# A change to a kernel

A Trainium2 kernel in raw Bass. Each change is traced through the code before it is run; then its result is given, and at the end why.

## The inputs

From the reference program:

~~~python
D_MODEL = 1024
BATCH = 1
SEQ = 512
DEPTH = 1
DEC_BATCH = 8
DEC_SEQ = 8
PAST_LEN = 256
PAGE_SIZE = 128
N_HEADS = 8
N_KV = 2
GROUP = N_HEADS // N_KV
HEAD_DIM = 64
ATTN_W = N_HEADS * HEAD_DIM
KV_W = N_KV * HEAD_DIM
CMP_LEN = 32
CMP_STRIDE = 16
SEL_LEN = 64
N_SEL = 8
WINDOW = 512
Q_BLOCK = 128
FORCE_BONUS = 1000.0
CONV_CH = D_MODEL // 2
CONV_WIDTH = 31
D_FF = 2816
FFN_CONV_WIDTH = 3
IN_W = ATTN_W + 6 * KV_W + 3 * N_HEADS + 2 * CONV_CH + 2 * D_MODEL
EPS = 1e-6
NEG = -1e30
TINY = 1e-30
kernel_name = "nsa_conformer_gated_hybrid_step"
~~~

The reference program's inputs, by name, type and shape:

~~~text
x_prompt: float32 [1, 512, 1024]
x_sample: float32 [8, 8, 1024]
cache_kv: float32 [1, 20, 128, 4, 2, 64]
state_kv_win: float32 [1, 8, 256, 2, 2, 64]
state_conv: float32 [1, 8, 30, 512]
state_ffn: float32 [1, 8, 2, 5632]
page_table: int32 [8, 2]
norm_mix_pre: float32 [1, 1024]
norm_mix_post: float32 [1, 1024]
norm_ffn_pre: float32 [1, 1024]
norm_ffn_post: float32 [1, 1024]
w_in: float32 [1, 1024, 4376]
w_phi_k: float32 [1, 2048, 64]
b_phi_k: float32 [1, 64]
w_phi_v: float32 [1, 2048, 64]
b_phi_v: float32 [1, 64]
w_attn_out: float32 [1, 512, 1024]
conv_w: float32 [1, 31, 512]
conv_b: float32 [1, 512]
conv_ln_g: float32 [1, 512]
conv_ln_b: float32 [1, 512]
w_conv_out: float32 [1, 512, 1024]
w_out: float32 [1, 1024, 1024]
w_up: float32 [1, 1024, 5632]
ffn_conv_w: float32 [1, 3, 5632]
ffn_conv_b: float32 [1, 5632]
w_down: float32 [1, 2816, 1024]
~~~

## The kernel

This version passes the check below. Parts that the changes do not touch are left out, as marked.

~~~python
from contextlib import ExitStack
import concourse.bass as bass
from concourse import mybir
F32 = mybir.dt.float32
F32R = mybir.dt.float32r
BF16 = mybir.dt.bfloat16
I32 = mybir.dt.int32
ALU = mybir.AluOpType
ACT = mybir.ActivationFunctionType
AX = mybir.AxisListType
P = 128
D = 1024
KT = D // P
SEQ = 512
DB, DT = 8, 8
NS = DB * DT
NT = SEQ + NS
TT = 5
HALF = NT // 2
PAST = 256
PAGE = 128
NPG = DB * PAST // PAGE
HEADS, KVH, G, HD = 8, 2, 4, 64
CL, CS = 32, 16
NCP = (SEQ - CL) // CS + 1
NCS = (PAST + DT - CL) // CS + 1
CC_T = SEQ + DB * PAST
NCALL = (CC_T - CL) // CS + 1
CH = 512
CT = CH // P
CW = 31
HIST = CW - 1
SB_S = HIST + DT
EXT = HIST + SEQ + DB * SB_S
FF = 2816
FT = FF // P
FW = 3
UEXT = 2 + SEQ + DB * (2 + DT)
CEXT = UEXT - 2
EPS = 1e-6
NEG = -1e30
TINY = 1e-30
OFF_KV = 512
OFF_GATE = OFF_KV + 6 * 128
OFF_GLU = OFF_GATE + 24
OFF_MRG = OFF_GLU + 2 * CH
IN_W = OFF_MRG + 2 * D
ROWS = [P] * 4 + [NS]
P_FW = 0
P_CW = P_FW + FW * 2 * FT
P_FB = P_CW + CW * CT
P_CB = P_FB + 2 * FT
P_GPRE = P_CB + CT
P_GFFN = P_GPRE + KT
P_LNG = P_GFFN + KT
P_LNB = P_LNG + CT
P_ALL = P_LNB + CT
S_GLU = 0
S_KV = S_GLU + 2 * CT
S_Q = S_KV + 6
S_GATE = S_Q + 4
S_G1 = S_GATE + 1
S_G0 = S_G1 + KT
S_MRG = S_G0 + KT
S_OUT = S_MRG + KT
S_UP = S_OUT + KT
S_DOWN = S_UP + 2 * FT
S_END = S_DOWN + FT
KV_SLOT = (2, 3, 0, 4, 1, 5)
S_CMP_K = S_KV + 1
S_CST = S_KV + 5
S_CMP_V = S_Q + 1
S_TOK = S_Q
S_GTOK = S_G1 + 1
S_GSEL = S_G1 + 3
S_VC = S_G1 + 5
LN_MEAN, LN_XC, LN_SQ, LN_VAR, LN_TAKE = (13, 29), (14, 30), (15, 31), (45, 47), (46, 48)
SEQ_GROUPS = [(0, 3), (3, 3), (6, 2)]
AHEAD = 1
def slot_dmas(s):
    if S_Q <= s < S_GATE:
        return 2
    if S_MRG <= s < S_OUT:
        return 3
    return 1
def raw_value(s):
    return 16 * sum(slot_dmas(x) for x in range(s % 2, s + 1, 2))
UNITS = [(4 + hf, 0, g, c) for hf in range(2) for c in (0, 1, 2) for g in range(KVH)]
UNITS += [(i, r, g, c) for i in (3, 2, 1, 0) for r in range(G) for c in (1, 2) for g in range(KVH)]
NU = len(UNITS)
NPAIR = NU // 2
LAST = [max(n for n, u in enumerate(UNITS) if u[0] == q) for q in range(6)]
LN_ADD = (4, 6, 8, 36, 38, 40)
LN_ROOT, LN_NORM, LN_SWISH = NU, NU, NU + 6
FIRST = [min(n for n, u in enumerate(UNITS) if u[0] == q) for q in range(6)]
def tap_plan():
    plan, done = [], [0, 0, 0]
    for s in range(S_G0):
        new = list(done)
        for _ in range(4):
            ready = [c for c in range(3) if s >= 2 * (c + 1) and new[c] < CW]
            if ready:
                new[min(ready, key=lambda c: new[c])] += 1
        plan.append([(c, done[c], new[c]) for c in range(3)])
        done = new
    assert done == [CW] * 3
    return plan
TAPS = tap_plan()
def place(q):
    return 5 - q if q < 4 else q - 4
FILL = [(2, 2)] * 6 + [(1, 1)] * 16 + [(2, 1), (2, 1), (2, 0)] * 2 + [(2, 2)] * 10 + [(4, 4), (2, 2), (2, 2)]
def fill_at(p, place):
    x = sum(a + b for a, b in FILL[:p])
    return (x, x + FILL[p][0]) if place == 0 else (x + FILL[p][0], x + sum(FILL[p]))
FILL_END = [min(p for p in range(len(FILL)) if fill_at(p, 1)[1] >= 8 * (j + 1)) for j in range(2 * KT)]
assert sum(a + b for a, b in FILL) == 16 * KT and len(FILL) == NPAIR + 3
assert all(fill_at(p, 1)[1] == 8 * (j + 1) for j, p in enumerate(FILL_END))
def width(n):
    q, _, _, c = UNITS[n]
    return (q + 1) * P if q < 4 else (DB * NCS if c == 0 else PAST + NS)
def build_layer(nc, x_prompt, x_sample, cache_kv, state_kv_win, state_conv, state_ffn, page_table,
# ... lines 122 to 127 left out
    with ctx:
        base = (nc.sbuf_base + 63) // 32 * 32
        def at(name, shape, dt, col):
            return nc.alloc_sbuf_tensor_at(name, shape, dt, offset=base + 4 * col)
        A = 0
        B = A + 2 * KT * NT
        C = B + 6 * 1024
        DD = C + 4 * NT
        E = DD + 6 * NT
        FV = E + TT * 768
        GK = FV + NPG * P
        H = GK + 2 * DB * PAST
        I = H + NPG * P
        J = I + 4096 + 2 * CC_T + 2 * 768
        K = J + CT * EXT + CT * NT + 8
# ... lines 143 to 149 left out
        qT = at("qT", [P, G, NT], F32, C)
# ... lines 151 to 173 left out
        sc = at("sc", [P, HEADS, NCP], F32, I + 9728)
# ... lines 175 to 213 left out
        used = [K]
        def small(name, shape, dt=F32):
            cols = 1
            for d in shape[1:]:
                cols *= d
            if dt == BF16:
                cols = (cols + 1) // 2
            t = at(name, shape, dt, used[0])
            used[0] += (cols + 7) // 8 * 8
            return t
# ... lines 224 to 230 left out
        rsel = small("rsel", [P, G])
        cneg = small("cneg", [P, 4, NCP])
        c01 = small("c01", [P, 4, NCP])
        mean_w = small("mean_w", [P, P])
        par = small("par", [P, P_ALL])
        bphi = small("bphi", [P, 2])
        ss = small("ss", [P, TT])
        ssh = small("ssh", [P, 2, TT])
        rstd = small("rstd", [P, TT])
        nmax = small("nmax", [P, NU])
        esum = small("esum", [P, NU])
        rinv = small("rinv", [P, NU])
        gtok = small("gtok", [P, TT, 24])
        gsel4 = small("gsel4", [P, 2, 6, G])
        gsel = small("gsel", [P, 2, 6])
        kcmp = small("kcmp", [P, NCP + DB * NCS])
        vcmpT = small("vcmpT", [P, NCP + DB * NCS])
        vcp = small("vcp", [NCP, P])
        vcs = small("vcs", [DB * NCS, P])
        qs = small("qs", [P, 2, P])
        cmax = small("cmax", [P, HEADS])
        csum = small("csum", [P, HEADS])
        cgate = small("cgate", [P, HEADS])
        ptab = small("ptab", [1, NPG], I32)
        pT3 = at("pT3", [P, 512], F32, used[0])
        sfT = small("sfT", [P, 2 * FT, 2 * DB])
        pT_at = [pT[:, 0, :], pT[:, 1, :], pT[:, 2, :], pT3[:, :]]
        assert base + 4 * used[0] <= nc.sbuf_usable_end, (base + 4 * used[0], nc.sbuf_usable_end)
        ps = ctx.enter_context(nc.psum_tensor("ps", [P, 8, 512], F32))
        pf = ps[:, :, :].rearrange("p b n -> p (b n)")
        LO = 512 - HALF
        def pair(q, a=0, b=NT, m=P):
            return pf[0:m, 1024 * q + LO + a:1024 * q + LO + b]
        def sem(name):
            return ctx.enter_context(nc.semaphore(name))
        raw_in = [sem("raw_in0"), sem("raw_in1")]
        hi_done = sem("hi_done")
        lo_done = sem("lo_done")
        slot_used = sem("slot_used")
        par_in = sem("par_in")
        scv_in = sem("scv_in")
        x_in = [sem(f"x_in{i}") for i in range(TT)]
        ptab_in = sem("ptab_in")
        bphi_in = sem("bphi_in")
        page_in = [sem("page_in0"), sem("page_in1")]
        phi_in = sem("phi_in")
        pool_init = sem("pool_init")
        const_ok = sem("const_ok")
        par_t = sem("par_t")
        par_ok = sem("par_ok")
# ... lines 281 to 301 left out
        q_ok = sem("q_ok")
        gt_ok = sem("gt_ok")
        mid_t = sem("mid_t")
        gtok_ok = sem("gtok_ok")
        g1_ok = sem("g1_ok")
        g0_full = sem("g0_full")
        g0_ev = sem("g0_ev")
        ktok_t = sem("ktok_t")
        ktok_ok = sem("ktok_ok")
        cst_t = sem("cst_t")
        cst_ok = sem("cst_ok")
        cst_out = sem("cst_out")
        kv_out = sem("kv_out")
        win_out = sem("win_out")
        cmp_mm = sem("cmp_mm")
        cmp_part = sem("cmp_part")
        cmp_sum = sem("cmp_sum")
        cmp_ok = sem("cmp_ok")
        vc_t = sem("vc_t")
        vc_ok = sem("vc_ok")
        rsel_ok = sem("rsel_ok")
        gsel_mm = sem("gsel_mm")
        gsel_ok = sem("gsel_ok")
        qs_ok = sem("qs_ok")
        s_full = sem("s_full")
        nmax_ok = sem("nmax_ok")
        exp_ok = sem("exp_ok")
        rinv_ok = sem("rinv_ok")
        scaled = sem("scaled")
        pt_full = sem("pt_full")
        pt_part = sem("pt_part")
        pt_ok = sem("pt_ok")
        pt_odd = sem("pt_odd")
        pt_half = sem("pt_half")
        pv_done = sem("pv_done")
        cs_half = sem("cs_half")
        cs_full = sem("cs_full")
        cs_step = sem("cs_step")
        ce_in = sem("ce_in")
        ce_ok = sem("ce_ok")
        pc_ok = sem("pc_ok")
        pct_full = sem("pct_full")
        pct_ok = sem("pct_ok")
        oh_ok = sem("oh_ok")
        ol_ok = sem("ol_ok")
        ln_mean = sem("ln_mean")
        ln_sum = sem("ln_sum")
        ln_xc = sem("ln_xc")
        ln_sq = sem("ln_sq")
        ln_var = sem("ln_var")
        ln_step = sem("ln_step")
        ln_rs = sem("ln_rs")
        ln_xn = sem("ln_xn")
        silu_ok = sem("silu_ok")
# ... lines 356 to 422 left out
        def out_w(st):
            if st < 2:
                b = (S_OUT + st) % 2
                return wh[:, b, :], wl[:, b, :]
            if st < 4:
                return wo1[:, st - 2, 0, :], wo1[:, st - 2, 1, :]
            if st < 6:
                return wo2[:, st - 4, 0, :], wo2[:, st - 4, 1, :]
            return wo3[:, st - 6, :], wo3[:, 2, :] if st == 6 else wo4[:, :]
        def out_ps(i):
            q = 1024 * (i if i < 4 else 2)
            return pf[0:ROWS[i], q:q + D]
        def z2_ps(i):
            q = 1024 * (0, 1, 3, 1, 3)[i]
            return pf[:, q:q + KT * ROWS[i]].rearrange("p (k t) -> p k t", t=ROWS[i])
        def z2_piece(n):
            i, a, b, h, c0 = ((0, 0, P, 0, 0), (1, 0, P, 0, P), (2, 0, 32, 0, 2 * P), (2, 32, P, 1, 0),
                              (3, 0, P, 1, 96), (4, 0, NS, 1, 96 + P))[n]
            return i, z2_ps(i)[:, :, a:b], z2[:, h, 0, :, c0:c0 + b - a], z2[:, h, 1, :, c0:c0 + b - a]
        def tap(c, l, part):
            w = par[:, P_CW + l * CT + c:P_CW + l * CT + c + 1]
            if part == 0:
                return w, ext[:, c, l:l + SEQ], yc[:, c, 0:SEQ]
            return (w, ext[:, c, HIST + SEQ:EXT].rearrange("p (b t) -> p b t", t=SB_S)[:, :, l:l + DT],
                    yc[:, c, SEQ:NT].rearrange("p (b t) -> p b t", t=DT))
# ... lines 448 to 453 left out
            def ring_free(s):
                sp.wait_ge(hi_done, s - 1)
                sp.wait_ge(lo_done, s - 1)
            def col_tile(s, v, c0, n=P):
                if s >= 2:
                    ring_free(s)
                dst = rawk[:, s % 2] if n == P else raw[:, s % 2, 0:KT * n].rearrange("p (k n) -> p k n", n=n)
                sp.dma_start(dst, v[:, :, c0:c0 + n]).then_inc(raw_in[s % 2], 16)
# ... lines 462 to 510 left out
        def _(pool):
            pool.sem_inc(h_mul, AHEAD)
            pool.dma_start(ptab[:, :], page_table.rearrange("b j -> (b j)").unsqueeze(0)).then_inc(ptab_in, 16)
            init = [0]
            def fill(t, v):
                pool.wait_ge(pool_init, init[0])
                nc.gpsimd.memset(t, v).then_inc(pool_init, 1)
                init[0] += 1
            def select(t, op, fillv, b0, pattern, cm):
                pool.wait_ge(pool_init, init[0])
                nc.gpsimd.affine_select(out=t, in_=t, compare_op=op, fill=fillv, base=b0, pattern=pattern,
                                        channel_multiplier=cm).then_inc(pool_init, 1)
                init[0] += 1
            fill(ident[:, :], 0.0)
            select(ident[:, :], ALU.not_equal, 1.0, 0, [[-1, P]], 1)
            pool.wait_ge(pool_init, init[0])
            nc.gpsimd.tensor_copy(identb[:, :], ident[:, :]).then_inc(const_ok, 1)
            pool.wait_ge(ptab_in, 16)
            def load_page(n):
                if n >= 2:
                    pool.wait_ge(past_t, n - 1)
                    pool.wait_ge(vcopy, 2 * (n - 1))
                pg = pool.value_load(ptab[0:1, n:n + 1], min_val=0, max_val=cache_kv.shape[1] - 1)
                pool.dma_start(page[:, n % 2, 0:512], cache_v[bass.ds(pg, 1)].rearrange("a t n -> (a t) n"))\
                    .then_inc(page_in[n % 2], 16)
                pool.dma_start(page[:, n % 2, 512:768], swin_v[n]).then_inc(page_in[n % 2], 16)
            load_page(0)
            load_page(1)
            fill(causal[:, :], 0.0)
            select(causal[:, :], ALU.is_ge, NEG, 0, [[-1, P]], 1)
            fill(rowsel[:, :, :], 1.0)
            for g in range(KVH):
                select(rowsel[g * HD:(g + 1) * HD, :, :].rearrange("k h p -> k (h p)"), ALU.is_equal, 0.0, 0,
                       [[-DT, DB], [0, G], [-1, DT]], 1)
            fill(newmask[:, :], 0.0)
            for g in range(KVH):
                rows = slice(g * HD, (g + 1) * HD)
                select(newmask[rows, :], ALU.is_ge, NEG, 0, [[-1, NS]], 1)
                select(newmask[rows, :], ALU.is_ge, NEG, DT - 1, [[DT, DB], [0, DT]], -1)
            fill(cmpmask[:, :], 0.0)
            for g in range(KVH):
                rows = slice(g * HD, (g + 1) * HD)
                select(cmpmask[rows, :], ALU.is_ge, NEG, 0, [[-DT, DB], [0, NCS]], 1)
                select(cmpmask[rows, :], ALU.is_ge, NEG, DT - 1, [[DT, DB], [0, NCS]], -1)
            fill(rselT[:, :], 1.0)
            select(rselT[:, :], ALU.is_equal, 0.0, 0, [[0, 4], [-1, G], [0, DT]], 1)
            fill(cneg[:, :, :], 0.0)
            select(cneg[:, :, :], ALU.is_ge, NEG, 1 - CL, [[P, 4], [-CS, NCP]], 1)
            fill(c01[:, :, :], 1.0)
            select(c01[:, :, :], ALU.is_ge, 0.0, 1 - CL, [[P, 4], [-CS, NCP]], 1)
            pool.wait_ge(pool_init, init[0])
            nc.gpsimd.memset(mean_w[:, :], 1.0 / CH).then_inc(const_ok, 1)
            for j, w in enumerate((w_phi_k, w_phi_v)):
                v = w[0].rearrange("(f t h) e -> h f t e", f=2, h=HD)
                for g in range(KVH):
                    for f in range(2):
                        pool.dma_start(phi[g * HD:(g + 1) * HD, j, :, f ^ g, :], v[:, f]).then_inc(phi_in, 16)
            for g in range(KVH):
                for q, b in enumerate((b_phi_k, b_phi_v)):
                    pool.dma_start(bphi[g * HD:(g + 1) * HD, q:q + 1], b[0].unsqueeze(1)).then_inc(bphi_in, 16)
            for n in range(NPG):
                pool.wait_ge(page_in[n % 2], 32 * (n // 2 + 1))
                nc.gpsimd.tensor_copy(vsel[:, n, :], page[:, n % 2, 384:512]).then_inc(vcopy, 1)
                nc.gpsimd.tensor_copy(vwin[:, n, :], page[:, n % 2, 640:768]).then_inc(vcopy, 1)
                if n + 2 < NPG:
                    load_page(n + 2)
            pool.dma_start(wins_v[:, 0:PAST, :], state_kv_win[0].rearrange("b t a g h -> b t (a g h)"))\
                .then_inc(win_out, 16)
            for j in range(2):
# ... lines 580 to 582 left out
            for l in range(1, CW):
                pool.wait_ge(conv_prod, 2 * (l + 1))
                if l > 1:
                    pool.wait_ge(conv_3, l - 1)
                nc.gpsimd.tensor_tensor(yc[:, CT - 1, :], yc[:, CT - 1, :], cprod[:, l % 3, :], ALU.add)\
                    .then_inc(conv_3, 1)
            pool.wait_ge(gsel_ok, 1)
            for n, (q, r, g, c) in enumerate(UNITS):
# ... lines 591 to 595 left out
                if n in LN_ADD:
# ... lines 597 to 607 left out
                    nc.gpsimd.tensor_tensor(lnv[:, :], src[:, 0, :] if j % 3 == 0 else lnv[:, :], src[:, j % 3 + 1, :],
                                            ALU.add).then_inc(ln_sum, 1)
            pool.wait_ge(c_step, 2 * CT)
            pool.wait_ge(m_attn, 1)
# ... lines 612 to 646 left out
        def _(act):
# ... lines 648 to 658 left out
            def hi(s):
                act.wait_ge(raw_in[s % 2], raw_value(s))
                if s >= 2:
                    act.wait_ge(slot_used, s - 1)
                n = KT * 24 if s == S_GATE else 1024
                nc.scalar.copy(wh[:, s % 2, 0:n], raw[:, s % 2, 0:n]).then_inc(hi_done, 1)
            for t in range(TT + 1):
                if t < TT:
# ... lines 667 to 679 left out
            act.wait_ge(par_ok, 2)
            act.wait_ge(sq_done, TT)
            for k in range(KT):
                act.wait_ge(z_full, k + 1)
                nc.scalar.activation(zh[:, k, :], pf[:, 1024 * (k % 4):1024 * (k % 4) + NT], ACT.Copy,
                                     scale=par[:, P_GPRE + k:P_GPRE + k + 1]).then_inc(zhi_ok, 1)
            def cmp_bias(j):
                dst = (kcmp, vcmpT)[j]
                act.wait_ge(cmp_sum, 2 * (j + 1))
                for g in range(KVH):
                    rows = slice(g * HD, (g + 1) * HD)
                    nc.scalar.activation(dst[rows, 0:NCP], ps[rows, 4 + g, 0:NCP], ACT.Identity,
                                         bias=bphi[rows, j:j + 1]).then_inc(cmp_ok, 1)
                    c0, nb = SEQ // CS, PAST // CS
                    nc.scalar.activation(
                        dst[rows, NCP:].rearrange("p (b n) -> p b n", n=NCS),
                        ps[rows, 4 + g, c0:c0 + DB * nb].rearrange("p (b n) -> p b n", b=DB)[:, :, 0:NCS],
                        ACT.Identity, bias=bphi[rows, j:j + 1]).then_inc(cmp_ok, 1)
            def cmp_halves(j):
                act.wait_ge(cmp_mm, 2 * (j + 1))
                if j == 0:
                    act.wait_ge(vcopy, 2 * NPG)
                else:
                    act.wait_ge(cst_out, 16 * (1 + DB))
                for g in range(KVH):
                    nc.scalar.copy(ctmp[:, g, :], ps[:, 4 + g, 0:CC_T // CS]).then_inc(cmp_part, 1)
            def state_rows_out():
                act.wait_ge(vcopy, 2 * NPG)
                act.wait_ge(cst_t, 1)
                nc.scalar.copy(cst[96:96 + HIST, 2, :], ps[0:HIST, 5, :]).then_inc(cst_ok, 1)
                for q, (_, nb) in enumerate(SEQ_GROUPS):
                    act.wait_ge(cst_t, q + 2)
                    nc.scalar.copy(cst[0:nb * SB_S, q, :], ps[0:nb * SB_S, (6, 7, 4)[q], :]).then_inc(cst_ok, 1)
                act.wait_ge(cst_ok, 4)
                act.dma_start(conv_prompt[0, 0], cst[96:96 + HIST, 2, :]).then_inc(cst_out, 16)
                for b in range(DB):
                    r0 = (b % 3) * SB_S + DT
                    act.dma_start(conv_sample[0, b], cst[r0:r0 + HIST, b // 3, :]).then_inc(cst_out, 16)
            def kv_rows(i):
                act.wait_ge(ktok_t, i + 1)
                b0 = 6 * 512
                nc.scalar.copy(ktok[0:ROWS[i], i, :], pf[0:ROWS[i], b0:b0 + 768]).then_inc(ktok_ok, 1)
            def kv_rows_out(i):
                act.wait_ge(ktok_ok, i + 1)
                act.dma_start(kvp_v[i * P:(i + 1) * P, :], ktok[:, i, 0:512]).then_inc(kv_out, 16)
                act.dma_start(winp_v[i * P:(i + 1) * P, :], ktok[:, i, 512:768]).then_inc(kv_out, 16)
# ... lines 726 to 742 left out
            def cmp_exp(i):
                act.wait_ge(ce_in, i + 1)
                if i >= 1:
                    act.wait_ge(pc_ok, i)
                nc.scalar.activation(se[:, :, :], sc[:, :, :], ACT.Exp).then_inc(ce_ok, 1)
            def past(n):
                act.wait_ge(past_t, n + 1)
                bk = 4 + n % 4
                a0 = (SEQ + n * P) // CS
                for j in range(2):
                    nc.scalar.copy(cc[:, j, :, a0:a0 + P // CS],
                                          ps[:, bk, j * P:(j + 1) * P].rearrange("p (a s) -> p s a", s=CS))\
                        .then_inc(past_ev, 1)
                nc.scalar.copy(kpast[:, :, n * P:(n + 1) * P],
                                      ps[:, bk, 256:512].rearrange("p (j t) -> p j t", j=2)).then_inc(past_ev, 1)
            for s in range(S_G0):
# ... lines 759 to 767 left out
                elif s < S_Q:
                    nc.scalar.copy(kvT[:, KV_SLOT[s - S_KV], :], pair(e % 2)).then_inc(kv_ok, 1)
                elif s < S_GATE:
                    nc.scalar.mul(qT[:, s - S_Q, :], pair(e % 2), HD ** -0.5).then_inc(q_ok, 1)
                elif s == S_GATE:
                    act.wait_ge(ktok_t, TT)
# ... lines 774 to 797 left out
                if s == S_GATE:
                    act.wait_ge(q_ok, G)
                    nc.scalar.copy(qs[:, :, :].rearrange("p h (b r t) -> p (h b) r t", r=G, t=DT),
                                   qT[:, :, SEQ:NT].rearrange("p r (b t) -> p b r t", t=DT)).then_inc(qs_ok, 1)
                if s == S_GTOK:
                    act.wait_ge(mid_t, 1)
                    nc.scalar.copy(gtok[:, 0:4, :], ps[:, 5, 0:96].rearrange("p (i c) -> p i c", c=24))\
                        .then_inc(gtok_ok, 1)
                    nc.scalar.copy(gtok[0:NS, 4, :], ps[0:NS, 5, 96:120]).then_inc(gtok_ok, 1)
                if s == S_VC:
                    act.wait_ge(vc_t, 1)
                    nc.scalar.copy(vcp[:, :], ps[0:NCP, 6, 256:256 + P]).then_inc(vc_ok, 1)
                    nc.scalar.copy(vcs[:, :], ps[0:DB * NCS, 6, 384:384 + P]).then_inc(vc_ok, 1)
            def gate_out(j):
                t = j // 2
# ... lines 813 to 820 left out
                else:
                    act.wait_ge(pv_done, LAST[5] + 1)
                nc.scalar.copy(g0_at[t][:, (j % 2) * HALF:(j % 2 + 1) * HALF], ps[:, 3, 0:HALF]).then_inc(g0_ev, 1)
            act.wait_ge(cst_out, 16 * (1 + DB))
            act.wait_ge(conv_3, CW - 1)
            for n in range(NU + 7):
# ... lines 827 to 833 left out
                if 0 <= m < NU and m % 2:
# ... lines 835 to 838 left out
                    if q < 4:
                        nc.scalar.copy(pT_at[m % 4][:, 0:width(m)], ps[:, 4 + m % 2, 0:width(m)]).then_inc(pt_odd, 1)
                    elif c == 0:
                        nc.scalar.copy(pT_at[m % 4][0:DB * NCS, 0:P], ps[0:DB * NCS, 4 + m % 2, 0:P])\
                            .then_inc(pt_odd, 1)
                    else:
                        nc.scalar.copy(pT_at[m % 4][:, 0:PAST], ps[:, 4 + m % 2, 0:PAST]).then_inc(pt_half, 1)
                        nc.scalar.copy(pT_at[m % 4][0:NS, PAST:PAST + P], ps[0:NS, 4 + m % 2, PAST:PAST + P])\
                            .then_inc(pt_odd, 1)
# ... lines 848 to 890 left out
            def gate_0(m):
                if m >= 2:
                    act.wait_ge(m_sum, m - 1)
                nc.scalar.activation(ms[:, m % 2, 0, :], g0_at[m], ACT.Sigmoid).then_inc(m_sig, 1)
# ... lines 895 to 901 left out
            for st in range(2, 8):
                s = S_OUT + st
                act.wait_ge(raw_in[s % 2], raw_value(s))
                act.wait_ge(slot_used, S_MRG)
                nc.scalar.copy(out_w(st)[0], raw[:, s % 2, :]).then_inc(hi_done, 1)
            def square(i, half, s_end, junk_i, done):
                if half == 1:
                    act.wait_ge(d_tile, i + 1)
                else:
                    act.wait_ge(slot_used, s_end)
                m = ROWS[i]
                nc.scalar.activation(junk_i[0:m], ps[0:m, (half * TT + i) % 8, :], ACT.Square,
                                     accum_out=ssh[0:m, half, i:i + 1]).then_inc(done, 1)
            def square_out(i):
                act.wait_ge(o_tile, i + 1)
                m = ROWS[i]
                nc.scalar.activation(hb[0:m, i, :], out_ps(i), ACT.Square, accum_out=ss[0:m, i:i + 1]).then_inc(o_sq, 1)
            def root_out(i):
                act.wait_ge(rs2_step, 2 * i + 2)
                m = ROWS[i]
                nc.scalar.activation(rstd[0:m, i:i + 1], ss[0:m, i:i + 1], ACT.Sqrt).then_inc(rs2, 1)
            def square_x1(i):
                act.wait_ge(x1_ok, i + 1)
                m = ROWS[i]
                nc.scalar.activation(hb[0:m, i, :], x1[0:m, i, :], ACT.Square,
                                     accum_out=ss[0:m, i:i + 1]).then_inc(sq3, 1)
            def root_x1(i):
                act.wait_ge(rs3_step, 2 * i + 2)
                m = ROWS[i]
                nc.scalar.activation(rstd[0:m, i:i + 1], ss[0:m, i:i + 1], ACT.Sqrt).then_inc(rs3, 1)
            def z2_high(n):
                i, src, high, _ = z2_piece(n)
                act.wait_ge(z2_full, i + 1)
                if n < 3:
                    act.wait_ge(slot_used, S_OUT + 4)
                else:
                    act.wait_ge(o_tile, TT)
                if n == 3:
                    act.wait_ge(z2_ok, 3)
                nc.scalar.copy(high, src).then_inc(z2_hi, 1)
            for t in range(6):
                if t < 3:
# ... lines 944 to 966 left out
            with act.Fori(0, FT) as i:
                for j in range(2):
                    b = (S_UP + j) % 2
                    act.wait_ge(raw_in[b], 16 * i + raw_value(S_UP + j + 2))
                    act.wait_ge(slot_used, 2 * i + (S_UP + j + 1))
                    nc.scalar.copy(wh[:, b, :], raw[:, b, :]).then_inc(hi_done, 1)
                    act.wait_ge(cv_step, 6 * i + AHEAD)
                    nc.scalar.copy(u[:, j, 2:2 + SEQ], pair(j, 0, SEQ)).then_inc(u_ev[j], 1)
                    nc.scalar.copy(u[:, j, 2 + SEQ:UEXT].rearrange("p (b t) -> p b t", t=DT + 2)[:, :, 2:DT + 2],
                                   pair(j, SEQ, NT).rearrange("p (b t) -> p b t", t=DT)).then_inc(u_ev[j], 1)
                act.wait_ge(cv_step, 6 * i + 3 + AHEAD)
                nc.scalar.activation(cv[:, 0, :], cv[:, 0, :], ACT.Gelu_apprx_tanh).then_inc(act_ok, 1)
            for kc in range(FT // 2):
                hi(S_DOWN + kc + 2)
                for q in range(2 * kc, min(2 * kc + 2, 11)):
                    act.wait_ge(ul_t, q + 1)
                    nc.scalar.copy(ustage[:, q * 512:(q + 1) * 512], ps[0:18, 5 + q % 3, :]).then_inc(ul_ev, 1)
            act.wait_ge(ffn_out, 32)
            act.wait_ge(gp2_in, 16)
            def root4(i):
                act.wait_ge(rs4_step, 2 * i + 2)
                m = ROWS[i]
                nc.scalar.activation(rstd[0:m, i:i + 1], ss[0:m, i:i + 1], ACT.Sqrt).then_inc(rs4, 1)
# ... lines 990 to 1001 left out
        def _(dve):
            def lo(s):
                dve.wait_ge(hi_done, s + 1)
                n = KT * 24 if s == S_GATE else 1024
                nc.vector.tensor_tensor(wl[:, s % 2, 0:n], raw[:, s % 2, 0:n], wh[:, s % 2, 0:n].bitcast(F32),
                                        ALU.subtract).then_inc(lo_done, 1)
# ... lines 1008 to 1040 left out
            def conv_taps(done, tiles, l0, l1):
                for l in range(l0, l1):
                    for part in range(2):
                        for n, c in enumerate(tiles):
                            w, src, dst = tap(c, l, part)
                            if l == 0:
                                if part == 0 and n == 0:
                                    dve.wait_ge(hist_ok, 2 * CT)
                                    dve.wait_ge(ext0, 1)
                                    dve.wait_ge(glu_p, tiles[-1] + 1)
                                    dve.wait_ge(glu_ok, tiles[-1] + 1)
                                nc.vector.tensor_scalar(dst, src, w, par[:, P_CB + c:P_CB + c + 1], ALU.mult,
                                                        ALU.add).then_inc(done, 1)
                            else:
                                dve.wait_ge(done, (2 * (l - 1) + part) * len(tiles) + n + 1)
                                nc.vector.scalar_tensor_tensor(dst, src, w, dst, ALU.mult, ALU.add)\
                                    .then_inc(done, 1)
            cstep = [0]
            def link(ins):
                cstep[0] += 1
                ins.then_inc(cs_step, 1)
                dve.wait_ge(cs_step, cstep[0])
            def cmp_soft(i):
                dve.wait_ge(cs_full, i + 1)
                link(nc.vector.tensor_tensor(
                    sc[:, :, :], ps[:, 7, 0:HEADS * 32].rearrange("p (h n) -> p h n", n=32)[:, :, 0:NCP],
                    cneg[:, 3 - i, :].unsqueeze(1).broadcast_to([P, HEADS, NCP]), ALU.add))
                link(nc.vector.tensor_reduce(cmax[:, :], sc[:, :, :], AX.X, ALU.max))
                nc.vector.tensor_tensor(sc[:, :, :], sc[:, :, :],
                                        cmax[:, :].unsqueeze(2).broadcast_to([P, HEADS, NCP]),
                                        ALU.subtract).then_inc(ce_in, 1)
            def cmp_norm(i):
                dve.wait_ge(ce_ok, i + 1)
                if i >= 1:
                    dve.wait_ge(pct_full, 2 * i)
                link(nc.vector.tensor_tensor(se[:, :, :], se[:, :, :],
                                             c01[:, 3 - i, :].unsqueeze(1).broadcast_to([P, HEADS, NCP]), ALU.mult))
                link(nc.vector.tensor_reduce(csum[:, :], se[:, :, :], AX.X, ALU.add))
                link(nc.vector.tensor_scalar(csum[:, :], csum[:, :], TINY, None, ALU.max))
                link(nc.vector.reciprocal(csum[:, :], csum[:, :]))
                link(nc.vector.tensor_tensor(cgate[:, :], csum[:, :], gtok[:, 3 - i, 0:HEADS], ALU.mult))
                nc.vector.tensor_tensor(sm[:, :, :], se[:, :, :],
                                        cgate[:, :].unsqueeze(2).broadcast_to([P, HEADS, NCP]),
                                        ALU.mult).then_inc(pc_ok, 1)
            def cmp_turn(i, hf):
                dve.wait_ge(pct_full, 2 * i + hf + 1)
                if i >= 2:
                    dve.wait_ge(pv_done, LAST[3 - (i - 2)] + 1)
                nc.vector.tensor_copy(pcT[:, i % 2, 4 * hf:4 * hf + 4, :].rearrange("p h t -> p (h t)"),
                                      ps[0:NCP, 7, :]).then_inc(pct_ok, 1)
            for s in range(S_G0):
                if s < S_G0 - 1:
# ... lines 1093 to 1108 left out
                if s == S_GSEL:
# ... lines 1110 to 1112 left out
                    for hf in range(2):
                        nc.vector.tensor_tensor(
                            gsel4[:, hf], ps[:, 5, 128 + 32 * hf:128 + 32 * hf + 24].rearrange("p (c r) -> p c r", r=G),
                            rsel[:, :].unsqueeze(1).broadcast_to([P, 6, G]), ALU.mult).then_inc(rsel_ok, 1)
                    dve.wait_ge(rsel_ok, 3)
                    nc.vector.tensor_reduce(gsel[:, :, :].rearrange("p h c -> p (h c)"),
# ... lines 1119 to 1224 left out
            def gained(i, half, sq, out, gain, done):
                dve.wait_ge(sq, half * TT + i + 1)
                m = ROWS[i]
                cols = slice(half * 512, (half + 1) * 512)
                nc.vector.tensor_tensor(out[0:m, i, cols], ps[0:m, (half * TT + i) % 8, :], gain[0:m, cols],
                                        ALU.mult).then_inc(done, 1)
            def first_half(sq, pre):
                dve.wait_ge(sq, TT)
                nc.vector.tensor_scalar(ssh[:, 0, 0:4], ssh[:, 0, 0:4], 1.0 / D, EPS, ALU.mult, ALU.add)\
                    .then_inc(pre, 1)
                nc.vector.tensor_scalar(ssh[0:NS, 0, 4:5], ssh[0:NS, 0, 4:5], 1.0 / D, EPS, ALU.mult, ALU.add)\
                    .then_inc(pre, 1)
            def mean_square(i, sq, pre, step):
                m = ROWS[i]
                dve.wait_ge(sq, TT + i + 1)
                dve.wait_ge(pre, 2)
                nc.vector.scalar_tensor_tensor(ss[0:m, i:i + 1], ssh[0:m, 1, i:i + 1], 1.0 / D, ssh[0:m, 0, i:i + 1],
                                               ALU.mult, ALU.add).then_inc(step, 1)
                dve.wait_ge(step, 2 * i + 1)
                nc.vector.reciprocal(ss[0:m, i:i + 1], ss[0:m, i:i + 1]).then_inc(step, 1)
            def add_normed(i, src, rs, ev, ok):
                m = ROWS[i]
                dve.wait_ge(rs, i + 1)
                dve.wait_ge(ev, TT + i + 1)
                nc.vector.scalar_tensor_tensor(x1[0:m, i, :], src[0:m, i, :], rstd[0:m, i:i + 1], x1[0:m, i, :],
                                               ALU.mult, ALU.add).then_inc(ok, 1)
            def scaled_out(i):
                dve.wait_ge(o_sq, i + 1)
                m = ROWS[i]
                nc.vector.tensor_scalar(ss[0:m, i:i + 1], ss[0:m, i:i + 1], 1.0 / D, EPS, ALU.mult, ALU.add)\
                    .then_inc(rs2_step, 1)
                dve.wait_ge(rs2_step, 2 * i + 1)
                nc.vector.reciprocal(ss[0:m, i:i + 1], ss[0:m, i:i + 1]).then_inc(rs2_step, 1)
                nc.vector.tensor_tensor(hb[0:m, i, :], out_ps(i), gpost[0:m, :], ALU.mult).then_inc(o_ev, 1)
            def add_out(i):
                dve.wait_ge(rs2, i + 1)
                dve.wait_ge(o_ev, i + 1)
                m = ROWS[i]
                nc.vector.scalar_tensor_tensor(x1[0:m, i, :], hb[0:m, i, :], rstd[0:m, i:i + 1], x1[0:m, i, :],
                                               ALU.mult, ALU.add).then_inc(x1_ok, 1)
            def mean_x1(i):
                dve.wait_ge(sq3, i + 1)
                m = ROWS[i]
                nc.vector.tensor_scalar(ss[0:m, i:i + 1], ss[0:m, i:i + 1], 1.0 / D, EPS, ALU.mult, ALU.add)\
                    .then_inc(rs3_step, 1)
                dve.wait_ge(rs3_step, 2 * i + 1)
                nc.vector.reciprocal(ss[0:m, i:i + 1], ss[0:m, i:i + 1]).then_inc(rs3_step, 1)
            def norm_x1(i):
                dve.wait_ge(rs3, i + 1)
                m = ROWS[i]
                nc.vector.scalar_tensor_tensor(hb[0:m, i, :], x1[0:m, i, :], rstd[0:m, i:i + 1], gffn[0:m, :],
                                               ALU.mult, ALU.mult).then_inc(xn2, 1)
            def z2_low(n):
                _, src, high, low = z2_piece(n)
                dve.wait_ge(z2_hi, n + 1)
                nc.vector.tensor_tensor(low, src, high.bitcast(F32), ALU.subtract).then_inc(z2_ok, 1)
# ... lines 1281 to 1312 left out
            with dve.Fori(0, FT) as i:
                for j in range(2):
# ... lines 1315 to 1333 left out
                    nc.vector.tensor_scalar(cv[:, j, :], u[:, j, 0:CEXT], par[:, bass.ds(t + P_FW, 1)],
                                            par[:, bass.ds(t + P_FB, 1)], ALU.mult, ALU.add).then_inc(cv_step, 1)
                    for l in (1, 2):
                        dve.wait_ge(cv_step, 6 * i + 3 * j + l + AHEAD)
                        nc.vector.scalar_tensor_tensor(cv[:, j, :], u[:, j, l:l + CEXT],
                                                       par[:, bass.ds(t + P_FW + l * 2 * FT, 1)],
                                                       cv[:, j, :], ALU.mult, ALU.add).then_inc(cv_step, 1)
                dve.wait_ge(h_mul, 2 * i + 2 + AHEAD)
                nc.vector.tensor_scalar(hh[:, bass.ds(i, 1), :], hs[:, :].unsqueeze(1), 1.0, None, ALU.mult)\
# ... lines 1343 to 1362 left out
        def _(pe):
            def three(out, a, b, start, stop):
                (ah, al), (bh, bl) = a, b
                nc.tensor.matmul(out, ah, bh, start=start, stop=False)
                nc.tensor.matmul(out, ah, bl, start=False, stop=False)
                return nc.tensor.matmul(out, al, bh, start=False, stop=stop)
            def tile(q, slot, k0, kn, src, m=P, view=None, halves=(0, 1)):
# ... lines 1370 to 1381 left out
                return last
            pe.wait_ge(const_ok, 1)
            pe.wait_ge(par_in, 16 * 9)
            nc.tensor.transpose(ps[:, 6, 0:P], par_raw[:, 0, :], ident[:, :])
# ... lines 1386 to 1388 left out
            def turn_x(src, full, taken):
                for k in range(KT):
                    if k == 3:
                        pe.wait_ge(par_ok, 2)
                    if k >= 4:
                        pe.wait_ge(taken, k - 3)
                    for i in range(TT):
                        c0 = 1024 * (k % 4) + i * P
                        mm = nc.tensor.transpose(pf[:, c0:c0 + ROWS[i]], src[0:ROWS[i], i, k * P:(k + 1) * P],
                                                 ident[0:ROWS[i], 0:ROWS[i]])
                    mm.then_inc(full, 1)
                pe.wait_ge(taken, KT)
# ... lines 1401 to 1408 left out
            def past(n):
                pe.wait_ge(page_in[n % 2], 32 * (n // 2 + 1))
                if n == 0:
                    pe.wait_ge(hist_ok, 2 * CT)
                    pe.wait_ge(par_ok, 2)
                if n >= 4:
                    pe.wait_ge(past_ev, 3 * (n - 3))
                for j, c0 in enumerate((0, 128, 256, 512)):
                    mm = nc.tensor.transpose(ps[:, 4 + n % 4, j * P:(j + 1) * P], page[:, n % 2, c0:c0 + P],
                                             ident[:, :])
                mm.then_inc(past_t, 1)
# ... lines 1420 to 1434 left out
            def cmp_join(j):
                pe.wait_ge(cmp_part, 2 * (j + 1))
                for g in range(KVH):
                    for f in range(2):
                        h = f ^ g
                        mm = nc.tensor.matmul(ps[g * HD:(g + 1) * HD, 4 + g, 0:NCALL], ident[:, h * HD:(h + 1) * HD],
                                              ctmp[:, g, f:f + NCALL], start=(f == 0), stop=(f == 1))
                    mm.then_inc(cmp_sum, 1)
            def state_rows():
                pe.wait_ge(cmp_ok, 4)
                for c in range(CT):
                    mm = nc.tensor.transpose(ps[0:HIST, 5, c * P:(c + 1) * P], ext[:, c, SEQ:SEQ + HIST], ident[:, :])
                mm.then_inc(cst_t, 1)
                for q, (b0, nb) in enumerate(SEQ_GROUPS):
                    if q == 2:
                        pe.wait_ge(cmp_ok, 4)
                    for c in range(CT):
                        c0 = HIST + SEQ + b0 * SB_S
# ... lines 1453 to 1455 left out
            def kv_rows(i):
                if i == 0:
                    pe.wait_ge(kv_ok, 6)
                    pe.wait_ge(cst_ok, 4)
                else:
                    pe.wait_ge(ktok_ok, i)
                for j in range(6):
                    c0 = 6 * 512 + j * P
                    mm = nc.tensor.transpose(pf[0:ROWS[i], c0:c0 + P], kvT[:, KV_SLOT[j], i * P:i * P + ROWS[i]], ident[:, :])
                mm.then_inc(ktok_t, 1)
            def cmp_scores(i):
                q0 = (3 - i) * P
                if i == 0:
                    pe.wait_ge(cmp_ok, 8)
                else:
                    pe.wait_ge(pct_ok, 2 * i)
                if i in (1, 2):
                    pe.wait_ge(ln_xc, CT * i)
                if i == 3:
                    pe.wait_ge(ln_step, 2)
                for h in range(HEADS):
                    g, r = h // G, h % G
                    if h == G:
                        pe.wait_ge(cs_half, i + 1)
                    mm = nc.tensor.matmul(ps[:, 7, h * 32:h * 32 + NCP], qT[g * HD:(g + 1) * HD, r, q0:q0 + P],
                                          kcmp[g * HD:(g + 1) * HD, 0:NCP], start=True, stop=True)
                    if h == G - 1:
                        mm.then_inc(cs_half, 1)
                mm.then_inc(cs_full, 1)
            z = (zh, zl)
            for s in range(S_G0):
                pe.wait_ge(lo_done, s + 1)
                if s >= 2:
                    t = s - 2
                    if t < S_KV and t % 2 == 0:
                        pe.wait_ge(sg_ok, t // 2 + 1)
                    elif t < S_KV:
                        pe.wait_ge(glu_p, t // 2 + 1)
                        pe.wait_ge(glu_ok, t // 2 + 1)
                    elif t < S_Q:
                        pe.wait_ge(kv_ok, t - S_KV + 1)
                    elif t < S_GATE:
                        pe.wait_ge(q_ok, t - S_Q + 1)
                    elif t == S_GATE:
                        pe.wait_ge(gt_ok, 1)
                    else:
# ... lines 1502 to 1523 left out
                if s == S_GTOK:
                    pe.wait_ge(cmp_ok, 8)
                    pe.wait_ge(gt_ok, 1)
                    pe.wait_ge(ktok_ok, TT)
# ... lines 1528 to 1531 left out
                if s == S_GSEL:
                    pe.wait_ge(const_ok, 2)
                    pe.wait_ge(gtok_ok, 2)
                    nc.tensor.transpose(ps[:, 5, 256:256 + G], rselT[:, :], ident[0:G, 0:G])
# ... lines 1536 to 1539 left out
                if s == S_VC:
                    pe.wait_ge(cmp_ok, 8)
                    nc.tensor.transpose(ps[0:NCP, 6, 256:256 + P], vcmpT[:, 0:NCP], ident[:, :])
                    nc.tensor.transpose(ps[0:DB * NCS, 6, 384:384 + P], vcmpT[:, NCP:], ident[:, :]).then_inc(vc_t, 1)
            def gate(x0, x1):
                for x in range(x0, x1):
# ... lines 1546 to 1556 left out
            def cmp_turn(i, hf):
                if hf == 0:
                    pe.wait_ge(pc_ok, i + 1)
                else:
                    pe.wait_ge(pct_ok, 2 * i + 1)
                for h in range(4):
                    mm = nc.tensor.transpose(ps[0:NCP, 7, h * P:(h + 1) * P], sm[:, 4 * hf + h, :], ident[:, :])
                mm.then_inc(pct_full, 1)
            def scores(p):
# ... lines 1566 to 1583 left out
                if c == 0:
                    for rows, bk in heads:
                        nc.tensor.matmul(ps[:, bk, 0:w], qs[rows, hf, :], kcmp[rows, NCP:], start=True, stop=False)
                    for rows, bk in heads:
                        nc.tensor.matmul(ps[:, bk, 0:w], rowsel[rows, hf, :], cmpmask[rows, :], start=False,
                                         stop=True).then_inc(s_full, 1)
                    return
                for b in range(4):
# ... lines 1592 to 1704 left out
            def attn_out(m):
                s = S_MRG + m
                pe.wait_ge(lo_done, s + 1)
                if m >= 2:
                    pe.wait_ge(m_mul, 2 * m - 2)
                tile(2 * (m % 2), s % 2, 0, CT, (oh, ol)).then_inc(m_attn, 1)
            def conv_out(m):
                s = S_MRG + m
                tile(2 * (m % 2) + 1, s % 2, CT, CT, (ch, cl_at)).then_inc(slot_used, 1)
# ... lines 1714 to 1724 left out
                def tile_mm(half, kc, i):
                    s = s0 + half * (kn // 2) + kc
                    for kk in range(2):
                        k = 2 * kc + kk
                        mm = three(ps[0:ROWS[i], (half * TT + i) % 8, :],
                                   (lhs[0][:, k, i * P:i * P + ROWS[i]], lhs[1][:, k, i * P:i * P + ROWS[i]]),
                                   (whc[:, s % 2, kk, :], wlc[:, s % 2, kk, :]), k == 0, k == kn - 1)
                    return mm
# ... lines 1733 to 1755 left out
            pe.wait_ge(m_mul, 2 * KT - 2)
            def out_mm(i, kc, half, used=False):
                w = [v.rearrange("p (k n) -> p k n", n=512) for v in out_w(2 * kc + half)]
                for kk in range(2):
                    k = 2 * kc + kk
                    mm = three(out_ps(i)[:, half * 512:(half + 1) * 512],
                               (mh[:, k, i * P:i * P + ROWS[i]], ml[:, k, i * P:i * P + ROWS[i]]),
                               (w[0][:, kk, :], w[1][:, kk, :]), k == 0, k == KT - 1)
                    if used:
                        mm.then_inc(slot_used, 1)
                return mm
            def turn_z2(i):
                pe.wait_ge(xn2, i + 1)
                for k in range(KT):
                    mm = nc.tensor.transpose(z2_ps(i)[:, k, :], hb[0:ROWS[i], i, k * P:(k + 1) * P],
                                             ident[0:ROWS[i], 0:ROWS[i]])
                mm.then_inc(z2_full, 1)
# ... lines 1773 to 1821 left out
            def last_rows(half, kc):
                if half or kc > 5:
                    return
                pe.wait_ge(u_kept, 4 * FT)
                for q in range(2 * kc, min(2 * kc + 2, 11)):
                    if q >= 3:
                        pe.wait_ge(ul_ev, q - 2)
                    for t in range(4):
                        mm = nc.tensor.transpose(ps[0:18, 5 + q % 3, t * P:(t + 1) * P], ulast[:, 4 * q + t, :],
                                                 ident[:, :])
                    mm.then_inc(ul_t, 1)
# ... lines 1833 to 1835 left out
_INS = ["x_prompt", "x_sample", "cache_kv", "state_kv_win", "state_conv", "state_ffn", "page_table",
# ... lines 1837 to 1839 left out
_OUTS = [(1, SEQ, D), (DB, DT, D), (1, 1, SEQ, 4, KVH, HD), (1, DB, DT, 4, KVH, HD), (1, 1, SEQ, 2, KVH, HD),
         (1, DB, PAST + DT, 2, KVH, HD), (1, 1, HIST, CH), (1, DB, HIST, CH), (1, 1, FW - 1, 2 * FF),
         (1, DB, FW - 1, 2 * FF)]
def kernel(**inputs):
# ... lines 1844 to 1849 left out
    for name in _INS:
        a = _np.ascontiguousarray(inputs[name])
        arrays[f"in_{name}_dram"] = a
        args.append(nc.dram_tensor(f"in_{name}_dram", a.shape, _mybir.dt.from_np(a.dtype), kind="ExternalInput").ap())
    for i, shape in enumerate(_OUTS):
        args.append(nc.dram_tensor(f"out_{i}_dram", shape, _mybir.dt.float32, kind="ExternalOutput").ap())
# ... lines 1856 to 1859 left out
~~~

## The check

Each version is built for the chip and then run in the instruction-level simulator with its race detector on. The run must end, and the outputs must be finite and agree with the reference within bounds. A version can fail by a data race, a semaphore race, a deadlock, NaN or inf, wrong values, a read of memory that it has not written, or a refusal by the build. The simulator fills memory that was never written with NaN and refuses most reads of bytes that still belong to an earlier tile.

## Change 1, to the kernel above

~~~diff
--- before.py
+++ after.py
@@ -253,6 +253,7 @@
         cgate = small("cgate", [P, HEADS])
         ptab = small("ptab", [1, NPG], I32)
         pT3 = at("pT3", [P, 512], F32, used[0])
+        kblk = at("kblk", [P, KVH, 32], F32, used[0])
         sfT = small("sfT", [P, 2 * FT, 2 * DB])
         pT_at = [pT[:, 0, :], pT[:, 1, :], pT[:, 2, :], pT3[:, :]]
         assert base + 4 * used[0] <= nc.sbuf_usable_end, (base + 4 * used[0], nc.sbuf_usable_end)
@@ -317,6 +318,7 @@
         cmp_part = sem("cmp_part")
         cmp_sum = sem("cmp_sum")
         cmp_ok = sem("cmp_ok")
+        kblk_ok = sem("kblk_ok")
         vc_t = sem("vc_t")
         vc_ok = sem("vc_ok")
         rsel_ok = sem("rsel_ok")
@@ -334,7 +336,6 @@
         pt_odd = sem("pt_odd")
         pt_half = sem("pt_half")
         pv_done = sem("pv_done")
-        cs_half = sem("cs_half")
         cs_full = sem("cs_full")
         cs_step = sem("cs_step")
         ce_in = sem("ce_in")
@@ -558,6 +559,7 @@
             select(cneg[:, :, :], ALU.is_ge, NEG, 1 - CL, [[P, 4], [-CS, NCP]], 1)
             fill(c01[:, :, :], 1.0)
             select(c01[:, :, :], ALU.is_ge, 0.0, 1 - CL, [[P, 4], [-CS, NCP]], 1)
+            fill(kblk[:, :, :], 0.0)
             pool.wait_ge(pool_init, init[0])
             nc.gpsimd.memset(mean_w[:, :], 1.0 / CH).then_inc(const_ok, 1)
             for j, w in enumerate((w_phi_k, w_phi_v)):
@@ -695,6 +697,12 @@
                         dst[rows, NCP:].rearrange("p (b n) -> p b n", n=NCS),
                         ps[rows, 4 + g, c0:c0 + DB * nb].rearrange("p (b n) -> p b n", b=DB)[:, :, 0:NCS],
                         ACT.Identity, bias=bphi[rows, j:j + 1]).then_inc(cmp_ok, 1)
+                if j == 0:
+                    act.wait_ge(const_ok, 2)
+                    act.wait_ge(cmp_ok, 4)
+                    for g in range(KVH):
+                        rows = slice(g * HD, (g + 1) * HD)
+                        nc.scalar.copy(kblk[rows, g, 0:NCP], kcmp[rows, 0:NCP]).then_inc(kblk_ok, 1)
             def cmp_halves(j):
                 act.wait_ge(cmp_mm, 2 * (j + 1))
                 if j == 0:
@@ -1063,8 +1071,9 @@
             def cmp_soft(i):
                 dve.wait_ge(cs_full, i + 1)
                 link(nc.vector.tensor_tensor(
-                    sc[:, :, :], ps[:, 7, 0:HEADS * 32].rearrange("p (h n) -> p h n", n=32)[:, :, 0:NCP],
-                    cneg[:, 3 - i, :].unsqueeze(1).broadcast_to([P, HEADS, NCP]), ALU.add))
+                    sc[:, :, :].rearrange("p (g r) n -> p g r n", g=KVH),
+                    ps[:, 7, 0:HEADS * 32].rearrange("p (r g n) -> p g r n", r=G, n=32)[:, :, :, 0:NCP],
+                    cneg[:, 3 - i, :].unsqueeze(1).unsqueeze(1).broadcast_to([P, KVH, G, NCP]), ALU.add))
                 link(nc.vector.tensor_reduce(cmax[:, :], sc[:, :, :], AX.X, ALU.max))
                 nc.vector.tensor_tensor(sc[:, :, :], sc[:, :, :],
                                         cmax[:, :].unsqueeze(2).broadcast_to([P, HEADS, NCP]),
@@ -1473,14 +1482,10 @@
                     pe.wait_ge(ln_xc, CT * i)
                 if i == 3:
                     pe.wait_ge(ln_step, 2)
-                for h in range(HEADS):
-                    g, r = h // G, h % G
-                    if h == G:
-                        pe.wait_ge(cs_half, i + 1)
-                    mm = nc.tensor.matmul(ps[:, 7, h * 32:h * 32 + NCP], qT[g * HD:(g + 1) * HD, r, q0:q0 + P],
-                                          kcmp[g * HD:(g + 1) * HD, 0:NCP], start=True, stop=True)
-                    if h == G - 1:
-                        mm.then_inc(cs_half, 1)
+                pe.wait_ge(kblk_ok, 2)
+                for r in range(G):
+                    mm = nc.tensor.matmul(ps[:, 7, r * 64:(r + 1) * 64], qT[:, r, q0:q0 + P],
+                                          kblk[:, :, :].rearrange("p g n -> p (g n)"), start=True, stop=True)
                 mm.then_inc(cs_full, 1)
             z = (zh, zl)
             for s in range(S_G0):
~~~

### Trace

1. The diff, hunk by hunk.
- SBUF: new `kblk` `[P, KVH, 32]` F32, 64 columns, at offset `used[0]`, between `pT3` and `sfT`.
- Semaphores: new `kblk_ok`; `cs_half` removed.
- Pool: `fill(kblk, 0.0)` before the second `const_ok` increment.
- ACT: `cmp_bias(0)` waits on `const_ok` and `cmp_ok`, then makes two copies from `kcmp` into `kblk`.
- DVE: `cmp_soft` reads bank 7 in r, g, n order and writes `sc` as g, r, n.
- PE: `cmp_scores` issues four matmuls with K=128 and N=64 into bank 7, instead of eight with K=64 and N=31.

2. Address of `kblk`. `at(...)` takes a column and does not advance `used[0]`; only `small` does, by `used[0] += (cols + 7) // 8 * 8`. Thus `pT3`, `kblk` and `sfT` all begin at one column. With U for that value, `pT3` spans U..U+511, `kblk` U..U+63, and `sfT` U..U+703 (44*16 = 704). The top of the allocation does not move, so space is unaffected. The question is whether `kblk` lives at a time when neither of the other two is written.

3. Writers before the first read. Pool zeroes all 64 columns. Its `pool.wait_ge(pool_init, init[0])` precedes the memset that raises `const_ok` to 2, so ACT's `act.wait_ge(const_ok, 2)` orders the zero fill before the copies. Pool reaches that line before its page copies, and `cmp_halves(0)` already needs `vcopy` 2*NPG = 32 from later Pool instructions. No cycle arises there.

4. The copies read `kcmp[rows, 0:31]`. For j=0 the activations post `cmp_ok` 2*KVH = 4 times, and `act.wait_ge(cmp_ok, 4)` covers those writes, the same-engine read included. g=0 fills partitions 0..63 of columns 0..30, and g=1 fills 64..127 of columns 32..62. The other halves and columns 31 and 63 stay zero, and each was written. PE's `kblk_ok` wait of 2 matches two increments. The contents are right at this point.

5. Matmul shape. For r=0..3 the output is `ps[:, 7, r*64:(r+1)*64]`, 256 of the bank's 512 columns. The moving operand is 64 columns and the stationary one is `qT[:, r, q0:q0+P]`, 128 by 128. Both are F32 and begin at partition 0. The block zeros remove the other KV head. Each matmul has `start=True`, which clears bits and not data (Trainium skill, PSUM page), and nothing accumulates afterwards, so four groups in one bank keep their results.

6. Removal of `cs_half`. Its wait separated matmuls on partition rows 0..63 from those on 64..127, two different row tiles writing one bank. The new matmuls span all rows, so that hazard is absent. Both the increment and its only printed wait are gone. `cs_full` still rises once per call and rides the last matmul; matmuls complete in program order (Trainium skill, TensorE page).

7. Layout in `cmp_soft`. Head h = g*4+r is read from column r*64+g*32+n and written to `sc` row g*4+r. For h=5 (g=1, r=1) that is columns 96..126, which the r=1 matmul wrote from `kblk` g=1. The mask operand repeats over g and r as `[P, 2, 4, 31]`, equal in shape to the other two. There is one PSUM input and one SBUF input. The indices agree.

8. Lifetime against `pT3`. `pT_at[3]` is `pT3[:, :]`. ACT's attention loop takes m odd and, for q>=4 and c nonzero, runs `nc.scalar.copy(pT_at[m % 4][:, 0:PAST], ps[:, 4 + m % 2, 0:PAST])`. UNITS begins (4,0,0,0), (4,0,1,0), (4,0,0,1), (4,0,1,1). Hence m=3 has q=4 and c=1, m%4=3, and writes columns 0..255 of `pT3` on all 128 partitions. That replaces every byte of `kblk`, its zeros included, with transposed attention probabilities.
 m=7 (c=0) writes partitions 0..55 of columns 0..127. m=11 (c=2) writes 0..255 on all partitions again. m=15 and later (q=3) write `0:width(m)` = 512 columns. No printed line rebuilds `kblk`; its copies sit under `if j == 0` in `cmp_bias`, which precedes the attention loop.

9. Are all four `cmp_scores` calls finished before m=3? For i=1 the PE waits `ln_xc` 4, for i=2 `ln_xc` 8, and for i=3 `ln_step` 2. `LN_XC` is (14, 30), places in the unit loop of `range(NU + 7)` trips, NU = 12+64 = 76. The lines that issue the `ln_xc` work are left out, but these constants place the first group at about unit 14 and the second at about 30.
 The loop tail of 7 trips bounds the lag of m behind n, so m=3 is copied by about n=10. The i=1 call therefore comes after the m=3 copy, and the i=2 and i=3 calls after many more.

10. A second line supports this order. `cmp_turn(i, hf)` on DVE waits `pv_done` of `LAST[3-(i-2)] + 1` when i>=2. For i=2 that is LAST[3]+1 = 28 and for i=3 LAST[2]+1 = 44. `cmp_scores(3)` waits `pct_ok` 6, which needs both i=2 turns and hence 28 finished value products. By then units 3, 7, 11, 15, 19, 23 and 27 have all passed through `pT3`. So the i=3 call on every schedule reads a `kblk` that holds probabilities. This rests on printed waits, with `pv_done` taken to count finished value products.

11. Effect. i=3 serves query tile 0 and reads keys that are softmax weights, finite and unrelated to `kcmp`. Both blocks are nonzero, so the KV heads mix too. The softmax stays finite and becomes a wrong compressed distribution in `sm`, which is transposed into `pcT` for the compressed branch. i=1 and i=2 suffer likewise.

12. Is it also a race? The PE read of `kblk` has no wait tied to the ACT copies into `pT3`. A copy for m needs PE's transposes of m first, and the value product of m needs the copy. If `cmp_scores(i)` stands outside the span between those two for a `pT3` pair, it is ordered on both sides; inside the span it would race. The call positions, `turn` and `values` are left out, so this stays possible and is not established.

13. `sfT`. Its writer is not printed. Since it already shares bytes with `pT3`, its use has to follow attention, later than every `kblk` read. It adds nothing before the damage of step 10.

14. Weighing. Mask layout, bank use, semaphores and operand shapes hold. The storage does not: `kblk` shares the first 64 columns of `pT3`, and `cmp_scores(3)` necessarily reads them after `pT3` writes. The values are written and finite, so NaN or an unwritten read is not expected. Ranked first is wrong values, from the waits of step 10; a race on the same bytes is second, dependent on unseen call placement. The forecast is a finite mismatch with the reference.

Verdict before the run: it gives wrong values (chance of passing: 3 in 100).

### Result

The version read memory that it had not written, or went out of bounds.

~~~text
RuntimeError: Attempt to read data for sbuf tensor kblk_156 (id: 113) accessed memory that's potentially conflicting with
  - pT3_155 (line 131, 
~~~

## Trying a fix

Steps 2 and 8 found this fault: kblk_156 (id 113) is read while pT3_155 holds the same bytes, both starting at used[0]. The message is cut after "line 131,". A repair must move kblk past the 512 columns of pT3; sfT spans 704, so no space is added.

~~~diff
--- before.py
+++ after.py
@@ -254,5 +254,5 @@
         ptab = small("ptab", [1, NPG], I32)
         pT3 = at("pT3", [P, 512], F32, used[0])
-        kblk = at("kblk", [P, KVH, 32], F32, used[0])
+        kblk = at("kblk", [P, KVH, 32], F32, used[0] + 512)
         sfT = small("sfT", [P, 2 * FT, 2 * DB])
         pT_at = [pT[:, 0, :], pT[:, 1, :], pT[:, 2, :], pT3[:, :]]
~~~

With U for used[0], kblk spans U+512..U+575, clear of pT3 and inside the 704 columns of sfT, so the space total is unchanged. The zeros and both key blocks then survive to cmp_scores(3). The remaining risk is the left-out writer of sfT: it likely follows the attention, because sfT already shares bytes with pT3. The layout and semaphores held in the trace, so a pass is expected. Chance of passing: 87 in 100.

The patched version passed the check.

The pass confirms that `kblk` at `used[0] + 512` conflicts with nothing that the check sees; it was not run on a chip. The patch ends the sharing with `pT3` and gives up no part of the change; `kblk` still shares bytes with `sfT`. "A repair must move kblk past the 512 columns of pT3" is too strong: any storage free over that lifetime would do. That `sfT` is written later was a guess at left-out lines.

## Why change 1 failed

The deciding rule is the stated check: most reads of bytes that belong to another tile are refused, finite or not, and this one was. Before the change `cmp_scores` read `kcmp` itself, whose columns `small` reserves by advancing `used[0]`; `at` reserves nothing. A chip would be harmed: the i=3 call waits for `pct_ok` 6, behind `pv_done` 28, so it would multiply by probabilities. That outcome was not run.

The trace in hindsight. Step 14 went wrong. Steps 2, 8 and 10 found the shared bytes and the order, but step 14 ranked wrong values first, because "The values are written and finite". The check's own text also refuses most reads of bytes that still belong to an earlier tile, and such a refusal comes ahead of any comparison of outputs. The printed lines showed this before the run.

Step 8 also miscounts: NCS is 15, so the m=7 copy covers `DB * NCS` = 120 partitions, 0..119, not 0..55. It omits the second copy of m=3, columns 256..383 on 64 partitions. Neither slip changes the finding. Step 13 says that `sfT`'s use "has to follow attention"; that is an inference from the overlap with `pT3`, likely but shown by no printed line.

The possible race of step 12 is not in the patched version, where `kblk` and `pT3` share no bytes.

To carry over. When a new tensor is placed by hand over an existing one, check whether any read of it follows a write to the same bytes under the other name, with no new write under its own name in between. If so, forecast for most reads this simulator's ownership refusal rather than wrong values, even where every byte is finite.
